# A change to a kernel

A Trainium2 kernel in raw Bass. Each change is traced through the code before it is run; then its result is given, and at the end why.

## The inputs

From the reference program:

~~~python
D_MODEL = 1024
BATCH = 1
SEQ = 256
DEPTH = 2
HEAD_DIM = 64
ROT_DIM = HEAD_DIM // 4
ROPE_THETA = 500000.0
EPS = 1e-6
Q_BLOCK = 128
A_HEADS = 4
IDX_HEADS = 8
IDX_DIM = 64
INDEX_TOPK = 256
B_HEADS = 4
MOBA_BLOCK = 256
MOBA_TOPK = 3
MOBA_Q_CHUNK = 16
C_HEADS = 4
C_VDIM = 2 * HEAD_DIM
D_FF = 2816
WIDTH_A = A_HEADS * HEAD_DIM
WIDTH_B = B_HEADS * HEAD_DIM
WIDTH_C = C_HEADS * C_VDIM
MIX_WIDTH = WIDTH_A + WIDTH_B + WIDTH_C
IN_SPLITS = (A_HEADS * HEAD_DIM, HEAD_DIM, HEAD_DIM, IDX_HEADS * IDX_DIM, IDX_DIM, IDX_HEADS,
             B_HEADS * HEAD_DIM, B_HEADS * HEAD_DIM, B_HEADS * HEAD_DIM,
             C_HEADS * 2 * HEAD_DIM, C_HEADS * 2 * HEAD_DIM, C_HEADS * C_VDIM,
             D_MODEL, D_MODEL, D_MODEL)
IN_WIDTH = sum(IN_SPLITS)
SSD_EXPAND = 2
SSD_D_INNER = SSD_EXPAND * D_MODEL
SSD_HEAD_DIM = 64
SSD_HEADS = SSD_D_INNER // SSD_HEAD_DIM
SSD_GROUPS = 4
SSD_HPG = SSD_HEADS // SSD_GROUPS
SSD_STATE = 128
SSD_CONV = 4
SSD_CHUNK = 128
def setup_inputs(seed=0):
    out = dict(first_inputs(seed))
    for name, value in second_inputs(seed + 1).items():
        if name != "x":
            out[name + "_2"] = value
    return out
def setup_inputs(seed=0):
    import zlib
    import numpy as np
    out = dict(_drawn_inputs(seed))
    spreads = {}
    factors = {'diff_subln_g': 3.215,
     'ln_ffn1_2': 5.673,
     'ln_mix_2': 3.231,
     'conv_b_2': 4.037,
     'ssd_norm_2': 19.364,
     'q_lora_norm_2': 8.0,
     'kv_lora_norm_2': 8.0,
     'q_norm_2': 8.0,
     'k_norm_2': 8.0,
     'ln_ffn2_2': 6.806,
     'd_skip_2': 8.0}
    for name, (base, spread) in spreads.items():
        noise = np.random.default_rng([zlib.crc32(name.encode()), seed]).standard_normal(out[name].shape)
        drawn = base * np.exp(spread * noise) if base else spread * noise
        out[name] = __import__('jax').numpy.asarray(drawn.astype(out[name].dtype))
    for name, factor in factors.items():
        out[name] = (out[name] * factor).astype(out[name].dtype)
    return out
~~~

## The kernel

This version passes the check below. Parts that the changes do not touch are left out, as marked.

~~~python
import math
import numpy as np
import concourse.bass as bass
from concourse import mybir
from contextlib import ExitStack
F32 = mybir.dt.float32
I32 = mybir.dt.int32
ALU = mybir.AluOpType
ACT = mybir.ActivationFunctionType
AX = mybir.AxisListType
P = 128
SEQ, D, DEPTH, FF = 256, 1024, 2, 2816
TT = SEQ // P
KD = D // P
# ... lines 15 to 19 left out
R32 = mybir.dt.float32r
HD = 64
I_H, C_H, CV, TOPK = 8, 4, 128, SEQ // 4
# ... lines 23 to 35 left out
KI2 = INNER // P
# ... lines 37 to 51 left out
def build_program(nc, t, out):
    ctx = ExitStack()
    with ctx:
        def sb(name, shape, dt=F32):
            return ctx.enter_context(nc.sbuf_tensor(name, shape, dt))
# ... lines 57 to 80 left out
        psum = ctx.enter_context(nc.psum_tensor("banks", [P, 8, 512], F32))
# ... lines 82 to 86 left out
        def place(name, at, *shape, dt=F32):
            assert at + int(np.prod(shape)) <= ARENA, (name, at)
            return nc.alloc_sbuf_tensor_at(name, [P, *shape], dt, offset=arena_at + 4 * at)
        landed = [sem(f"landed{i}") for i in range(RAW)]
        hi_made = sem("hi_made")
        lo_made = {"V": sem("lo_by_vector"), "G": sem("lo_by_gpsimd")}
        chunk_read = sem("chunk_read")
        filled = [sem(f"filled{i}") for i in range(8)]
        bank_read = [sem(f"bank_read{i}") for i in range(8)]
# ... lines 96 to 124 left out
        turned_high = sem("turned_high")
        act_vec = sem("act_vec")
        vec_act = sem("vec_act")
        KINDS = (0, 0, 1, 1)
# ... lines 129 to 144 left out
        class Banks:
# ... lines 146 to 155 left out
            def key(self, name):
                if name[0] == "<":
                    return self.layer - 1, name[1:]
                if name[0] == ">":
                    return self.layer + 1, name[1:]
                return self.layer, name
            def of(self, s, n):
                return s, n + sum(PER_LAYER[s][kind] for kind in KINDS[:self.layer])
            def begin(self, pe, name, pool="g", bank=None):
                if bank is None:
                    bank = self.next[pool] + (0 if pool == "g" else 4)
                    self.next[pool] = (self.next[pool] + 1) % 4
                if self.n[bank]:
                    pe.wait_ge(bank_read[bank], self.n[bank])
                self.n[bank] += 1
                assert self.key(name) not in self.at, name
                self.at[self.key(name)] = bank, self.n[bank], len(self.through)
                return psum[:, bank, :], filled[bank]
            def was_read(self, eng, name):
                eng.wait_ge(bank_read[self.at[self.key(name)][0]], self.at[self.key(name)][1])
            def was_filled(self, eng, name):
                eng.wait_ge(filled[self.at[self.key(name)][0]], self.at[self.key(name)][1])
# ... lines 178 to 188 left out
        def stream(sp, banks, chunks, extras, c0, c1):
            for c in range(c0, c1):
                for to, small, done in extras.get(c, ()):
                    sp.dma_start(to, small).then_inc(done, 16)
                src, kc, n = chunks[c]
                if c >= RAW:
                    sp.wait_ge(*banks.lo[c - RAW])
# ... lines 196 to 199 left out
        def second_parts(eng, banks, chunks, c):
            _, kc, n = chunks[c]
            eng.wait_ge(hi_made, c + 1)
            eng.tensor_tensor(w_lo[:, c % SPLIT, 0:kc * n], raw[:, c % RAW, 0:kc * n],
                              w_hi[:, c % SPLIT, 0:kc * n].bitcast(F32), ALU.subtract).then_inc(banks.lo[c][0], 1)
        def gpsimd_parts(pool, banks, chunks, c0, c1):
            for c in range(c0, c1):
                if banks.makers[c] == "G":
                    second_parts(pool, banks, chunks, c)
        class Split:
# ... lines 210 to 212 left out
            def upto(self, last):
                while self.c <= min(last, len(self.chunks) - 1):
                    c = self.c
                    _, kc, n = self.chunks[c]
                    if self.first:
                        self.eng.wait_ge(landed[c % RAW], self.banks.landed_at[c])
                        if c >= SPLIT:
                            self.eng.wait_ge(*self.banks.through[c - SPLIT])
                        self.eng.activation(w_hi[:, c % SPLIT, 0:kc * n], raw[:, c % RAW, 0:kc * n],
                                            ACT.Copy).then_inc(hi_made, 1)
                    elif self.banks.makers[c] == "V":
                        second_parts(self.eng, self.banks, self.chunks, c)
                    self.c += 1
            def read(self, name):
                bank, n, c = self.banks.at[self.banks.key(name)]
                self.upto(c + self.ahead)
                self.eng.wait_ge(filled[bank], n)
                return psum[:, bank, :], (bank_read[bank], n)
            def before(self, name):
                self.upto(self.banks.at[self.banks.key(name)][2] + self.ahead)
            def was_filled(self, name):
                self.before(name)
                self.banks.was_filled(self.eng, name)
            def was_read(self, name):
                self.before(name)
                self.banks.was_read(self.eng, name)
        def take(pe, banks, chunks):
            c = banks.chunks
            banks.chunks += 1
            _, kc, n = chunks[c]
            pe.wait_ge(*banks.lo[c])
# ... lines 244 to 250 left out
        def chunk_done(banks, mm, name):
            if name:
                bank, n, c = banks.at[banks.key(name)]
                mm.then_inc(filled[bank], 1)
# ... lines 255 to 260 left out
        def product(pe, banks, chunks, name, lhs, kt, ready=None, halves=False, between=None):
            k0 = 0
            while k0 < kt:
# ... lines 264 to 266 left out
                for i in range(TT):
# ... lines 268 to 273 left out
                    if i < TT - 1 and k0 + kc == kt:
                        bank = banks.at[banks.key(f"{name}.{i}")]
                        banks.at[banks.key(f"{name}.{i}")] = bank[0], bank[1], len(banks.through)
                        mm.then_inc(filled[bank[0]], 1)
# ... lines 278 to 284 left out
        def finish(steps):
            for _ in steps:
                pass
        def deep(pe, banks, chunks, name, lhs, kt, bank0=0, ready=None, between=None, mid=None, flip=0):
            bank = lambda half, i: bank0 + 2 * (half ^ flip) + i
            def part(chunk, k0, half):
# ... lines 291 to 294 left out
                for i in range(TT):
# ... lines 296 to 302 left out
                    if k0 + 2 == kt and (half, i) != (1, TT - 1):
                        at = banks.at[banks.key(f"{name}.{i}{half}")]
                        banks.at[banks.key(f"{name}.{i}{half}")] = at[0], at[1], len(banks.through)
                        mm.then_inc(filled[at[0]], 1)
# ... lines 307 to 323 left out
        def turn(pe, banks, name, tiles, pool="a", bank=None):
            ps, done = banks.begin(pe, name, pool, bank)
            for a, tile in enumerate(tiles):
                for i in range(TT):
                    n = tile(i).shape[1]
                    mm = pe.transpose(ps[0:n, a * SEQ + i * P:a * SEQ + (i + 1) * P], tile(i), ident)
            mm.then_inc(done, 1)
        def split_turned(sp_, v, name, hi, lo, k):
# ... lines 332 to 335 left out
            dve.tensor_tensor(o(lo), ps, o(hi).bitcast(F32), ALU.subtract).then_inc(read[0], 1)
        def norm_pe(pe, banks, n, update=None, js=range(4), ahead="", bank0=None):
            for j in js:
                if update and j % 2 == 0:
                    for i in range(TT):
                        banks.was_read(pe, f"{update}.{i}{j // 2}")
                turn(pe, banks, f"{ahead}hT{n}.{j}",
                     [lambda i, k=k: x[:, i, k * P:(k + 1) * P] for k in (2 * j, 2 * j + 1)],
                     bank=None if bank0 is None else bank0 + j)
        def high_turned(spa, name, hi, k, gain=None, first=False):
            if not first:
                spa.before(name)
            spa.banks.was_filled(spa.eng, name)
            ps = psum[:, spa.banks.at[spa.banks.key(name)][0], :]
            if gain is None:
                ins = spa.eng.activation(hi[:, k:k + 2, :].rearrange("p a b -> p (a b)"), ps, ACT.Copy)
            else:
                for a in range(2):
                    ins = spa.eng.activation(hi[:, k + a, :], ps[:, a * SEQ:(a + 1) * SEQ], ACT.Copy, scale=gain(k + a))
            ins.then_inc(turned_high, 1)
            spa.banks.highs += 1
            spa.banks.high_at[spa.banks.key(name)] = spa.banks.highs
        def low_turned(spv, name, hi, lo, k, gain=None):
            ps, read = spv.read(name)
            spv.eng.wait_ge(turned_high, spv.banks.high_at[spv.banks.key(name)])
            if gain is None:
                o = lambda d: d[:, k:k + 2, :].rearrange("p a b -> p (a b)")
                ins = spv.eng.tensor_tensor(o(lo), ps, o(hi).bitcast(F32), ALU.subtract)
            else:
                for a in range(2):
                    ins = spv.eng.scalar_tensor_tensor(lo[:, k + a, :], ps[:, a * SEQ:(a + 1) * SEQ], gain(k + a),
                                                       hi[:, k + a, :].bitcast(F32), ALU.mult, ALU.subtract)
            ins.then_inc(read[0], 1)
        def norm_act(spa, banks, n, gain, update=None, more=0):
# ... lines 370 to 383 left out
        def rsqrt_parts(v, ss, scale, out_, work):
# ... lines 385 to 389 left out
            for _ in range(3):
# ... lines 391 to 394 left out
        def rsqrt(v, ss, scale, out_, work):
            finish(rsqrt_parts(v, ss, scale, out_, work))
        rstd = stat[:, 2:4]
        def norm_dve(spv, v, banks, n, gain, update=None, factor=1.0, more=0):
# ... lines 399 to 404 stand in the diff
            rsqrt(v, stat[:, 0:2], 1.0 / D, rstd, (stat[:, 4:6], stat[:, 6:8]))
# ... lines 406 to 412 stand in the diff
            def ready(k):
                if k % 2 == 0:
                    banks.was_read(pe, f"hT{n}.{k // 2}")
            return ready
        FG = [(FF // 512 * 512, FF % 512)] + [(c0, 512) for c0 in range(0, FF - 511, 512)]
        act_hi = place("act_hi", 0, KF, SEQ, dt=R32)
        act_lo = place("act_lo", KF * SEQ, KF, SEQ, dt=R32)
        sg = place("sg", 2 * KF * SEQ, 2, TT, 512)
        act_tok = place("act_tok", 2 * KF * SEQ + 2048, 2, TT, 512)
        def ffn_chunks(gate, up, down, l, first):
            (g, gc), (u, uc) = gate, up
# ... lines 424 to 430 left out
        def ffn_pe(pe, banks, chunks, f, n, update=None, after=None, extra=None, hbank=None):
            h = (h_hi, h_lo)
            start_bank = 2 if f == 0 else 0
            banks.next["g"] = start_bank
            def up_name(j):
                return f"up{f}.{j}" if j else f"both{f}"
            def turn_acts(j):
                c0, width = FG[j]
                for q in range(width // 256):
                    if q == 0:
                        for i in range(TT):
                            banks.was_read(pe, f"{up_name(j)}.{i}")
# ... lines 443 to 448 stand in the diff
                    continue
# ... lines 450 to 457 stand in the diff
                elif k % 2 == 0:
                    banks.was_read(pe, f"actT{f}.0.0")
            down = deep(pe, banks, chunks, f"down{f}", (act_hi, act_lo), KF, ready=ready, between=after,
                        flip=0 if start_bank else 1)
            next(down)
            turn_acts(len(FG) - 1)
            finish(down)
        def ffn_act(spa, banks, f, n):
            act = spa.eng
            spa.before(f"hT{n}.3")
            act.wait_ge(*banks.of(rstd_made, n + 1))
            width = FG[0][1]
            for i in range(TT):
                ps, _ = spa.read(f"both{f}.{i}")
# ... lines 472 to 480 left out
        def ffn_dve(spv, v, banks, f, extra=None):
# ... lines 482 to 485 left out
            for j, (c0, width) in enumerate(FG):
                for i in range(TT):
                    if j:
                        ps, read = spv.read(f"up{f}.{j}.{i}")
                        spv.was_read(f"gate{f}.{j}.{i}")
# ... lines 491 to 495 left out
                    if j >= 2 and i == 0:
# ... lines 497 to 506 stand in the diff
        probs = place("probs", 20368, 2, 2, SEQ)
# ... lines 508 to 515 left out
        def scores_pe(pe, banks, s, step):
            for u, pairs in enumerate(step.maps):
                ps, done = banks.begin(pe, f"sc{s}.{u}", bank=4 + u)
# ... lines 519 to 521 left out
                mm.then_inc(done, 1)
        def turn_pe(pe, banks, s, step):
            if step.combined:
                pe.wait_ge(*banks.of(mixed_made, s + 1))
            else:
                pe.wait_ge(*banks.of(probs_made, s + 1))
            ps, done = banks.begin(pe, f"tp{s}", bank=6)
            for u in range(len(step.values)):
                for j in range(step.i + 1):
                    mm = pe.transpose(ps[:, u * SEQ + j * P:u * SEQ + (j + 1) * P],
                                      bufs.p[:, s % 2, u, j * P:(j + 1) * P], ident)
            mm.then_inc(done, 1)
        def values_pe(pe, banks, s, step):
            banks.was_read(pe, f"tp{s}")
            ps, done = banks.begin(pe, f"pv{s}", bank=7)
            for u, value in enumerate(step.values):
                for j in range(step.i + 1):
                    rhs = value(j)
                    n = rhs.shape[1]
                    mm = pe.matmul(ps[:, u * n:(u + 1) * n], bufs.pT[:, s % 2, u, j * P:(j + 1) * P], rhs,
                                   start=j == 0, stop=j == step.i)
            mm.then_inc(done, 1)
# ... lines 544 to 603 left out
        def copied(eng, to, ps, i, read):
            return eng.activation(to, ps, ACT.Copy, scale=rstd[:, i:i + 1]).then_inc(read[0], 1)
# ... lines 606 to 625 left out
        GATE_AT = (2, 3, 0, 1, 4, 5)
        Q_SCALE = {QA: (160, 5), QB: (170, 8), QC: (186, 8), KC: (202, 8)}
# ... lines 628 to 646 left out
        def q_scale(c0, i, h):
            at, nh = Q_SCALE[c0]
# ... lines 649 to 677 left out
        STEPS1 = 16
        def mix1_pe(pe, banks, chunks):
            h = (h_hi, h_lo)
            banks.next["g"] = 0
            gate_steps = [product(pe, banks, chunks, f"gg{j}", h, KD, halves=j >= 2) for j in range(6)]
            def main(j):
                finish(product(pe, banks, chunks, f"pj{j}", h, KD, h_ready(pe, banks, 1) if j == 0 else None,
                               between=(lambda: norm_pe(pe, banks, 1, "down0", (2, 3))) if j == 0 else None))
            def turn_qk(j, n, pool="a"):
                pe.wait_ge(*banks.of(laid, n))
                turn(pe, banks, f"tr{j}", QK[2 * j:2 * j + 2], pool)
            for j in range(3):
                main(j)
            for j in range(4):
                turn_qk(j, 1)
            main(3)
# ... lines 694 to 705 stand in the diff
            finish(gate_steps[0])
            finish(gate_steps[1])
            for j in (4, 5):
                banks.was_read(pe, f"tr{j}")
            steps = steps1()
            for s in range(STEPS1):
                if s in (4, 8):
                    for j in ((6, 8), (7, 9))[s == 8]:
                        banks.was_read(pe, f"tr{j}")
# ... lines 715 to 736 stand in the diff
            turn_o(3, 6)
            def ready(first):
                def wait(k):
                    if k % 2 == 0:
                        banks.was_read(pe, f"oT{(first + k) // 2}")
                return wait
            def turn_last():
                for s in range(STEPS1 - 4, STEPS1):
                    banks.was_read(pe, f"pv{s}")
                turn_o(0, 4)
            def turn_m(j, bank):
                pe.wait_ge(*banks.of(merged_half, j // 2 + 1))
                turn(pe, banks, f"mT{j}", [lambda i, k=k: merged_c[:, i, k * P:(k + 1) * P] for k in (2 * j, 2 * j + 1)],
                     bank=bank)
# ... lines 751 to 753 left out
            def ready_m(k):
                if k == 2:
                    turn_m(2, 0)
                    turn_m(3, 1)
# ... lines 758 to 764 stand in the diff
                        between=lambda: norm_pe(pe, banks, 2, "wo", (0, 1), bank0=4)))
        def mix1_act(spa, banks):
            act = spa.eng
            def main(j):
                c0, n = MG[j]
                for i in range(TT):
                    ps, read = spa.read(f"pj{j}.{i}")
                    copied(act, proj[:, i, c0:c0 + n], ps[:, 0:n], i, read)
# ... lines 773 to 776 left out
            def gate(j):
                at = 512 * GATE_AT[j]
                for i in range(TT):
                    ps, read = spa.read(f"gg{j}.{i}")
                    if j < 2:
                        act.activation(gates1[:, i, at:at + 512], ps, ACT.Sigmoid, scale=rstd[:, i:i + 1]).then_inc(read[0], 1)
                    else:
                        copied(act, gates1[:, i, at:at + 512], ps, i, read)
# ... lines 785 to 791 left out
            def value_squares(s, step):
                at = (s - 4) % 2 * C_H + (s - 4) // 2
                banks.was_read(act, f"pv{s}")
                act.activation(junk[:, at * CV:at * CV + CV], step.to[0], ACT.Square,
                               accum_out=c_squares[:, at:at + 1]).then_inc(squared, 1)
# ... lines 797 to 807 left out
            for i in range(TT):
# ... lines 809 to 815 left out
                main(4 + i)
                square(2 + i, 4 + i, (QC, KC)[i], 8)
            main(6)
            turned((4, 5))
            gate(0)
            gate(1)
            steps = steps1()
            for s in range(STEPS1 + 1):
                if s < STEPS1:
# ... lines 825 to 834 stand in the diff
                        value_squares(s - 2, steps[s - 2])
            high_turned(spa, "oT1", o_hi, 2)
            subg = lambda k: SUBG
            high_turned(spa, "oT2", o_hi, 4, subg)
            high_turned(spa, "oT3", o_hi, 6, subg)
            values_act(spa, banks, STEPS1 - 1, steps[STEPS1 - 1])
            high_turned(spa, "oT0", o_hi, 0)
# ... lines 842 to 850 left out
        def mix1_dve(spv, v, banks, m0):
            dve = spv.eng
            def lo(c):
                spv.upto(m0 + c)
# ... lines 855 to 898 left out
            for m, c0 in enumerate((KA, KI)):
                key = proj[:, :, c0:c0 + HD].unsqueeze(2).broadcast_to([P, TT, 2, HD])
# ... lines 901 to 947 left out
            steps = steps1()
# ... lines 949 to 1027 left out
        y_hi = place("y_hi", 0, KI2, SEQ, dt=R32)
        y_lo = place("y_lo", 10432, KI2, SEQ, dt=R32)
# ... lines 1030 to 1034 left out
        ys = place("ys", 22208, TT, D)
# ... lines 1036 to 1039 left out
        kT2 = place("kT2", 4096, 12, SEQ)
        probs2 = place("probs2", 0, 2, 2, SEQ)
        probsT2 = place("probsT2", 1024, 2, 2, SEQ)
        gates2 = place("gates2", 2048, TT, D)
        o2 = place("o2", 7872, TT, D)
        o2_hi = place("o2_hi", 0, KD, SEQ, dt=R32)
        o2_lo = place("o2_lo", 10432, KD, SEQ, dt=R32)
        m2 = place("m2", 12480, TT, D)
        m2_hi = place("m2_hi", 14528, KD, SEQ, dt=R32)
        m2_lo = place("m2_lo", 16576, KD, SEQ, dt=R32)
        QN, KN = vecs[:, 0:QKW], vecs[:, QKW:2 * QKW]
        DTB, ALOG, DSK = vecs[:, 384:416], vecs[:, 416:448], vecs[:, 448:480]
        both32 = lambda a: ssd_v[:, a:a + 64].rearrange("p (i h) -> p i h", i=TT)
# ... lines 1053 to 1066 left out
        STEPS2 = 8
# ... lines 1068 to 1111 left out
        def mix2_pe(pe, banks, chunks):
            h = (h_hi, h_lo)
            banks.next["g"] = 0
            ready = h_ready(pe, banks, 1)
# ... lines 1116 to 1124 left out
            def turn_x(g):
                pe.wait_ge(*banks.of(convolved, g + 3))
                for j in range(TT):
                    ps, done = banks.begin(pe, f"xs{g}{j}", "a")
                    for k in range(4):
                        mm = pe.transpose(ps[:, k * P:(k + 1) * P], xbcT[:, 4 * g + k, j * P:(j + 1) * P], ident)
                    mm.then_inc(done, 1)
            for p in range(6):
# ... lines 1133 to 1135 left out
                if p == 2:
                    pe.wait_ge(*banks.of(laid, 1))
                    ps, done = banks.begin(pe, "acum", "a")
                    for j in range(TT):
                        pe.matmul(ps[:, 32 * j:32 * j + 32], tri, dta[:, j, :], start=True, stop=True)
                    pe.matmul(ps[:, 64:96], ones[:, :], dta[:, 0, :], start=True, stop=True).then_inc(done, 1)
                if p == 4:
                    pe.wait_ge(*banks.of(convolved, 2))
                    for j in range(TT):
                        ps, done = banks.begin(pe, f"cb{j}", "a")
# ... lines 1146 to 1149 left out
                        mm.then_inc(done, 1)
                    ps, done = banks.begin(pe, "Bt", "a")
                    for g in range(GROUPS):
                        mm = pe.transpose(ps[:, g * P:(g + 1) * P], xbcT[:, 16 + g, 0:P], ident)
                    mm.then_inc(done, 1)
# ... lines 1155 to 1159 left out
            def state_of(g):
# ... lines 1161 to 1163 left out
                ps, done = banks.begin(pe, f"st{g}", "a")
                pe.matmul(ps, B_tok[:, g * P:(g + 1) * P], x_state[:, g % 2, :], start=True, stop=True).then_inc(done, 1)
            def off_of(g):
                banks.was_read(pe, f"st{g}")
                ps, done = banks.begin(pe, f"of{g}", "a")
                pe.matmul(ps, xbcT[:, 20 + g, P:SEQ], state[:, g % 2, :], start=True, stop=True).then_inc(done, 1)
# ... lines 1170 to 1188 left out
            for s in range(n + 2):
                if s < n:
                    g, j, hh = SCAN[s]
                    ps, done = banks.begin(pe, f"R{s}", bank=4 + s % 2)
# ... lines 1193 to 1196 left out
                    mm.then_inc(done, 1)
# ... lines 1198 to 1202 left out
                if s >= 2:
                    g, j, hh = SCAN[s - 2]
                    pe.wait_ge(*banks.of(maps_made, s - 1))
                    ps, done = banks.begin(pe, f"dg{s - 2}", bank=6 + s % 2)
# ... lines 1207 to 1210 left out
                    mm.then_inc(done, 1)
            def turn_y(qs):
                for q in qs:
                    pe.wait_ge(*banks.of(gated, q // 2 + 1))
                    turn(pe, banks, f"yT{q}", [lambda i, k=k: y[:, i, k * P:(k + 1) * P] for k in (2 * q, 2 * q + 1)])
            c = (c_hi, c_lo)
            for j in range(3):
                finish(product(pe, banks, chunks, f"uq{j}", c, 4))
                turn_y(range(2 * j, 2 * j + 2))
            turn_y((6, 7))
            for j in range(4):
# ... lines 1222 to 1228 stand in the diff
            for m, (buf, pes) in enumerate(((q2, q_pe), (kv2, k_pe))):
                step = QKW if m == 0 else 2 * P
                for p in range(4):
                    turn(pe, banks, f"qk{m}{p}", [lambda i, k=k: buf[:, i, k * step:k * step + P] for k in (2 * p, 2 * p + 1)])
                for p in range(2):
                    turn(pe, banks, f"qk{m}{4 + p}", [lambda i, k=k: pes[:, i, k * P:(k + 1) * P] for k in (2 * p, 2 * p + 1)])
            finish(so)
# ... lines 1236 to 1241 stand in the diff
                if s < STEPS2:
# ... lines 1243 to 1260 stand in the diff
                    turn_o(2)
                    turn_o(3)
                if k % 2 == 0:
                    banks.was_read(pe, f"oT{k // 2}")
            def turn_m(j):
                pe.wait_ge(*banks.of(merged_half, j // 2 + 1))
                turn(pe, banks, f"mT{j}", [lambda i, k=k: ys[:, i, k * P:(k + 1) * P] for k in (2 * j, 2 * j + 1)], bank=4 + j)
# ... lines 1268 to 1270 left out
            finish(deep(pe, banks, chunks, "ym", (o2_hi, o2_lo), KD, ready=ready_o, between=first_half))
            def ready_m(k):
                if k == 2:
                    turn_m(2)
                    turn_m(3)
                if k % 2 == 0:
# ... lines 1277 to 1283 stand in the diff
                act.wait_ge(*banks.of(conv_sums, j + 1))
                to = xbcT[:, 4 * XB[j]:4 * XB[j] + 4, :].rearrange("p a b -> p (a b)")
# ... lines 1286 to 1288 left out
            def narrow(i, name, c0, n):
                ps, read = spa.read(f"{name}.{i}")
                copied(act, tail[:, i, c0:c0 + n], ps[:, 0:n], i, read)
            narrow(0, "m0", 0, 512)
# ... lines 1293 to 1360 left out
            for j in range(3):
# ... lines 1362 to 1367 left out
                for q in (2 * j, 2 * j + 1):
                    high_turned(spa, f"yT{q}", y_hi, 2 * q, ssd_g)
            for q in (6, 7):
                high_turned(spa, f"yT{q}", y_hi, 2 * q, ssd_g)
# ... lines 1372 to 1376 left out
            for i in range(TT):
# ... lines 1378 to 1383 stand in the diff
            keys = lambda i: kv2[:, i, :].rearrange("p (h d) -> p h d", d=2 * P)[:, :, 0:NOPE]
# ... lines 1385 to 1387 left out
            for j in range(2):
                for i in range(TT):
                    ps, read = spa.read(f"gm{j}.{i}")
                    act.activation(ys[:, i, 512 * j:512 * j + 512], ps, ACT.Sigmoid, scale=rstd[:, i:i + 1]).then_inc(read[0], 1)
            for m, to in enumerate((qT2, kT2)):
                for p in range(6):
                    ps, read = spa.read(f"qk{m}{p}")
# ... lines 1395 to 1414 stand in the diff
            for i in range(TT):
                for j in (2, 3):
                    banks.was_read(act, f"gm{j}.{i}")
            for i in range(TT):
                act.activation(gates2[:, i, :], gates2[:, i, :], ACT.Sigmoid).then_inc(gates_done, 1)
            for j in range(4):
                high_turned(spa, f"mT{j}", m2_hi, 2 * j)
# ... lines 1422 to 1427 left out
        def mix2_dve(spv, v, banks, m0):
            dve = spv.eng
            def lo(c):
                spv.upto(m0 + c)
# ... lines 1432 to 1570 left out
            for j in range(3):
                ps, read = spv.read(f"uq{j}.1")
                v.link_read(dve.tensor_scalar(q2[:, 1, 512 * j:512 * j + 512], ps, rstd_q[:, 1:2], None, ALU.mult), read)
                lo((26, 27, 29)[j])
                for q in range(2 * j, 2 * j + 2):
                    low_turned(spv, f"yT{q}", y_hi, y_lo, 2 * q, ssd_g)
            for q in (6, 7):
                low_turned(spv, f"yT{q}", y_hi, y_lo, 2 * q, ssd_g)
            lo(32)
            dve.wait_ge(*banks.of(squares, 12))
            v.link(dve.tensor_reduce(stat[:, 142:144], stat[:, 144:152].rearrange("p (i a) -> p i a", i=TT), AX.X, ALU.add))
            rsqrt(v, stat[:, 142:144], 1.0 / INNER, rstd_y, (stat[:, 4:6], stat[:, 6:8]))
# ... lines 1583 to 1591 stand in the diff
            lo(35)
            rt = [tmp2[:, 512 * m:512 * m + 512].rearrange("p (i h d) -> p i h d", i=TT, d=32) for m in range(4)]
# ... lines 1594 to 1624 left out
            steps = steps2()
            for s in range(STEPS2 + 1):
                if s < STEPS2:
                    scores_dve(spv, v, banks, s, steps[s])
                if s >= 1:
                    mixed_dve(spv, v, s - 1, steps[s - 1])
            for j in range(4):
                low_turned(spv, f"oT{j}", o2_hi, o2_lo, 2 * j)
            for half in range(2):
                for i in range(TT):
                    ps, read = spv.read(f"ym.{i}{half}")
                    dve.wait_ge(*banks.of(gates_done, i + 1))
                    part = slice(512 * half, 512 * half + 512)
# ... lines 1638 to 1645 stand in the diff
        ang, turns, sn = ang[:, :], turns[:, :], sn[:, :]
        def rope_angles(dve, v):
            v.link(dve.memset(ones[:, :], 1.0))
            dve.wait_ge(io, 16 * 3)
            v.link(dve.memset(late_mask[:, 0:P], 0.0))
            v.link(dve.tensor_copy(late_mask[:, P:SEQ], cmask))
            v.link(dve.tensor_copy(posf[:, :, :], pos[:, :, :]))
            for i in range(TT):
                for m, (a0, n) in enumerate(((0, 8), (8, 32))):
                    v.link(dve.tensor_scalar(ang[:, i * 40 + a0:i * 40 + a0 + n],
                                             const[:, C_FREQ + a0:C_FREQ + a0 + n],
                                             posf[:, m, i:i + 1], None, ALU.mult))
            v.link(dve.tensor_scalar(turns, ang, 1.0 / (2 * math.pi), 12582912.0, ALU.mult, ALU.add))
            v.link(dve.tensor_scalar(turns, turns, 12582912.0, None, ALU.subtract))
            c1 = 6.28125
            c2 = float(np.round((2 * math.pi - c1) * 2 ** 21) / 2 ** 21)
            c3 = float(np.float32(2 * math.pi - c1 - c2))
            for c in (c1, c2, c3):
                v.link(dve.scalar_tensor_tensor(ang, turns, -c, ang, ALU.mult, ALU.add))
            dve.tensor_scalar(ang, ang, 3.1415925, -3.1415925, ALU.min, ALU.max).then_inc(rope_args, 1)
        def rope_tables(dve, v):
            dve.wait_ge(rope_sines, 2)
            v.link(dve.tensor_tensor(sn, sn, sn, ALU.mult))
            v.link(dve.tensor_scalar(rope[:, 0, :, :].rearrange("p a b -> p (a b)"), sn, -2.0, 1.0, ALU.mult, ALU.add))
        def gain(n):
            return lambda k: cols[:, 0, n * KD + k:n * KD + k + 1]
# ... lines 1672 to 1678 stand in the diff
        def gain_rows(L):
            l = slice(L % DEPTH, L % DEPTH + 1)
            if KINDS[L] == 0:
                return [(rows[0:24, 0, :], t["norm_g"][l].rearrange("o n (k p) -> (o n k) p", p=P), first_gains),
                        (rows[24:25, 0, :], t["diff_subln_g"][l], first_gains)]
            return [(rows[0:KD, 0, :], t["ln_ffn1_2"][l].rearrange("o (k p) -> (o k) p", p=P), first_gains)]
        chunks, makers, start, mixer_at, last_at, extras = [], [], [], [], [], {}
        for L in range(LAYERS):
            l = slice(L % DEPTH, L % DEPTH + 1)
            if KINDS[L] == 0:
# ... lines 1689 to 1703 left out
        banks = Banks(makers, landed_counts(chunks))
        def enter(L):
            banks.layer = L
            bufs.p, bufs.pT = ((probs, probsT), (probs2, probsT2))[KINDS[L]]
        with nc.Block() as block:
            @block.tensor
            def _(pe):
                enter(0)
                pe.wait_ge(const_in, 16)
                for half in range(2):
                    pe.wait_ge(x_in[half], 16)
                    norm_pe(pe, banks, 0, js=(2 * half, 2 * half + 1))
                def turn_gains(L, name):
                    n = N_GAINS[L]
# ... lines 1718 to 1743 stand in the diff
            def _(sp):
                sp.dma_start(const[:, 0:P], t["const"][:, 0:P]).then_inc(const_in, 16)
# ... lines 1746 to 1749 left out
                for to, src, done in gain_rows(0):
                    sp.dma_start(to, src).then_inc(done, 16)
# ... lines 1752 to 1755 left out
                for L in range(LAYERS):
                    enter(L)
                    stream(sp, banks, chunks, extras, max(start[L], 4), last_at[L] + 2)
                    if L < LAYERS - 1:
                        for name in ("gains0", "gains1") if KINDS[L] else ("<next_gains",) if L else ("gains",):
                            banks.was_filled(sp, name)
                        for to, src, done in gain_rows(L + 1):
                            sp.dma_start(to, src).then_inc(done, 16)
# ... lines 1764 to 1770 left out
                sp.wait_ge(io, 16 * 7)
            @block.gpsimd
# ... lines 1773 to 1782 stand in the diff
                for L in range(LAYERS):
                    enter(L)
                    banks.was_read(act, "<next_gains" if L else "gains")
# ... lines 1786 to 1791 left out
                    if KINDS[L] == 0:
                        norm_act(spa, banks, 1, gain(1), "down0")
                        mix1_act(spa, banks)
                        norm_act(spa, banks, 2, gain(2), "wo")
# ... lines 1796 to 1802 stand in the diff
            @block.vector
            def _(dve):
                v = Chain(dve, v_step)
                spv = Split(dve, banks, chunks, False)
                def gains_in(L, name):
                    n = N_GAINS[L]
                    ps, read = spv.read(name)
                    v.link_read(dve.tensor_copy(cols[:, 0, 0:n], ps[:, 0:n]), read)
                enter(0)
                gains_in(0, "gains")
# ... lines 1813 to 1825 stand in the diff
                        norm_dve(spv, v, banks, 2, gain(2), "wo", 1.0)
# ... lines 1827 to 1833 stand in the diff
def kernel(**inputs):
# ... lines 1835 to 1847 left out
~~~

## The check

Each version is built for the chip and then run in the instruction-level simulator with its race detector on. The run must end, and the outputs must be finite and agree with the reference within bounds. A version can fail by a data race, a semaphore race, a deadlock, NaN or inf, wrong values, a read of memory that it has not written, or a refusal by the build. The simulator fills memory that was never written with NaN and refuses most reads of bytes that still belong to an earlier tile. The race detector takes semaphore waits and drains, with what follows from them, as order. Queue order serves between TensorE's matmuls and transposes, except in the row-tile case below; on another engine it does not order a compute instruction's write after an earlier compute instruction's read, whatever the distance. It also counts as data races, when nothing orders them, two engines on one PSUM bank and 32-partition quadrant, reads included; two matmuls from different row tiles of one tiling mode into one bank and quadrant; and two Pool instructions in which different Q7 cores both read or both write the same 16 partitions, the cores being counted from each operand's start partition. A wait on an engine's compute instruction covers its earlier compute instructions. Most reads of SBUF or PSUM bytes last written under another tensor's name are refused, padding included.

## Change 1, to the kernel above

~~~diff
--- before.py
+++ after.py
@@ -399,6 +399,8 @@
             for half in range(2):
                 if update:
                     residual(spv, update, factor, half)
+                    if half:
+                        spv.upto(banks.at[banks.key(f"hT{n}.2")][2] + 2)
                 for j in (2 * half, 2 * half + 1):
                     low_turned(spv, f"hT{n}.{j}", h_hi, h_lo, 2 * j, gain)
             spv.eng.wait_ge(*banks.of(squares, 2 * (n + 1) + more))
@@ -406,7 +408,12 @@
             spv.eng.sem_inc(rstd_made, 1)
         def residual(spv, name, factor, half):
             for i in range(TT):
-                ps, read = spv.read(f"{name}.{i}{half}")
+                if half:
+                    spv.banks.was_filled(spv.eng, f"{name}.{i}{half}")
+                    bank, n, _ = spv.banks.at[spv.banks.key(f"{name}.{i}{half}")]
+                    ps, read = psum[:, bank, :], (bank_read[bank], n)
+                else:
+                    ps, read = spv.read(f"{name}.{i}{half}")
                 to = x[:, i, half * 512:half * 512 + 512]
                 spv.eng.scalar_tensor_tensor(to, ps, factor, to, ALU.mult, ALU.add).then_inc(read[0], 1)
         def h_ready(pe, banks, n):
@@ -443,6 +450,8 @@
                     turn(pe, banks, f"actT{f}.{j}.{q}",
                          [lambda i, k=k: act_tok[:, j % 2, i, k * P:(k + 1) * P] for k in (2 * q, 2 * q + 1)])
             for j in range(len(FG)):
+                if extra and j in extra:
+                    extra[j]()
                 if j == 0:
                     finish(product(pe, banks, chunks, up_name(0), h, KD, h_ready(pe, banks, n),
                                    between=(lambda: norm_pe(pe, banks, n, update, (2, 3), bank0=hbank)) if update else None))
@@ -450,8 +459,6 @@
                 finish(product(pe, banks, chunks, f"gate{f}.{j}", h, KD))
                 finish(product(pe, banks, chunks, up_name(j), h, KD))
                 turn_acts(j - 1)
-                if j == 2 and extra:
-                    extra()
             def ready(k):
                 if k % 2 == 0 and k < FG[0][0] // P:
                     banks.was_read(pe, f"actT{f}.{1 + k // 4}.{k % 4 // 2}")
@@ -497,10 +504,10 @@
                         banks.was_filled(dve, f"actT{f}.{j - 2}.{FG[j - 2][1] // 256 - 1}")
                     dve.scalar_tensor_tensor(act_tok[:, j % 2, i, 0:width], up, rstd[:, i:i + 1],
                                              sg[:, j % 2, i, 0:width], ALU.mult, ALU.mult).then_inc(read[0], 1)
+                if extra and j in extra:
+                    extra[j]()
                 if j:
                     parts_of(j - 1)
-                if j == 2 and extra:
-                    extra()
             parts_of(len(FG) - 1)
         def broadcast(row):
             return row.partition_broadcast(P)
@@ -694,12 +701,15 @@
             for j in range(4):
                 banks.was_read(pe, f"tr{j}")
             for i in range(TT):
+                steps = product(pe, banks, chunks, f"pj{4 + i}", h, KD, halves=True)
                 for p in range(4):
                     for u in range(2):
                         ps, done = banks.begin(pe, f"ix{i}{p}{u}", bank=4 + 2 * (p % 2) + u)
                         pe.matmul(ps[:, 0:(i + 1) * P], qk(4 + p, HD * u)[:, i * P:(i + 1) * P],
                                   qk(3, HD * u)[:, 0:(i + 1) * P], start=True, stop=True).then_inc(done, 1)
-                main(4 + i)
+                    if p:
+                        next(steps)
+                finish(steps)
             main(6)
             turn_qk(4, 2)
             turn_qk(5, 2)
@@ -715,22 +725,24 @@
                 scores_pe(pe, banks, s, steps[s])
                 if s % 4 < 3:
                     next(gate_steps[2 + s // 4])
-                else:
+                elif s < STEPS1 - 1:
                     finish(gate_steps[2 + s // 4])
                 if s in (2, 6):
                     for j in ((6, 8), (7, 9))[s == 6]:
                         turn_qk(j, 3, "g")
+                    banks.next["g"] ^= 2
                 if s >= 1:
                     turn_pe(pe, banks, s - 1, steps[s - 1])
                 if s >= 2:
                     values_pe(pe, banks, s - 2, steps[s - 2])
+            finish(gate_steps[5])
             def turn_o(j, bank):
                 turn(pe, banks, f"oT{j}", [lambda i, k=k: o1[:, i, k * P:(k + 1) * P] for k in (2 * j, 2 * j + 1)], bank=bank)
-            turn_pe(pe, banks, STEPS1 - 1, steps[STEPS1 - 1])
-            values_pe(pe, banks, STEPS1 - 2, steps[STEPS1 - 2])
             for s in range(4):
                 banks.was_read(pe, f"pv{s}")
             turn_o(1, 4)
+            turn_pe(pe, banks, STEPS1 - 1, steps[STEPS1 - 1])
+            values_pe(pe, banks, STEPS1 - 2, steps[STEPS1 - 2])
             pe.wait_ge(*banks.of(laid, 4))
             turn_o(2, 5)
             values_pe(pe, banks, STEPS1 - 1, steps[STEPS1 - 1])
@@ -758,7 +770,7 @@
                 if k % 2 == 0:
                     banks.was_read(pe, f"mT{k // 2}")
             o = lambda k: (o_hi[:, k:k + 4, :], o_lo[:, k:k + 4, :])
-            finish(deep(pe, banks, chunks, "yb", o(2), 2, 0, ready(2), mid=turn_last))
+            finish(deep(pe, banks, chunks, "yb", o(2), 2, 0, ready(2), mid=turn_last, flip=1))
             finish(deep(pe, banks, chunks, "ya", o(0), 2, 4, ready(0)))
             finish(deep(pe, banks, chunks, "yc", o(4), 4, 0, ready(4), between=first_half))
             finish(deep(pe, banks, chunks, "wo", (m_hi, m_lo), KD, 4, ready=ready_m,
@@ -825,10 +837,12 @@
                     probs_act(spa, s, steps[s])
                 if s in (2, 6):
                     turned(((6, 8), (7, 9))[s == 6])
-                if s % 4 == 3:
+                if s % 4 == 3 and s < STEPS1 - 1:
                     gate(2 + s // 4)
                 if s >= 1:
                     turned_act(spa, banks, s - 1, steps[s - 1])
+                if s == STEPS1 - 1:
+                    gate(5)
                 if s >= 2:
                     values_act(spa, banks, s - 2, steps[s - 2])
                     if steps[s - 2].combined:
@@ -1222,7 +1236,7 @@
                 finish(product(pe, banks, chunks, f"kv{j}", (c_hi[:, 4:6, :], c_lo[:, 4:6, :]), 2))
             for j in range(2):
                 finish(product(pe, banks, chunks, f"gm{j}", h, KD))
-            so = deep(pe, banks, chunks, "so", (y_hi, y_lo), KI2, ready=lambda k: banks.was_read(pe, f"yT{k // 2}"))
+            so = deep(pe, banks, chunks, "so", (y_hi, y_lo), KI2, ready=lambda k: banks.was_read(pe, f"yT{k // 2}"), flip=1)
             for _ in range(5):
                 next(so)
             pe.wait_ge(*banks.of(laid, 2))
@@ -1236,6 +1250,10 @@
             for m in range(2):
                 for p in range(6):
                     banks.was_read(pe, f"qk{m}{p}")
+            def turn_o(j):
+                for s in (2 * j, 2 * j + 1):
+                    banks.was_read(pe, f"pv{s}")
+                turn(pe, banks, f"oT{j}", [lambda i, k=k: o2[:, i, k * P:(k + 1) * P] for k in (2 * j, 2 * j + 1)], bank=4 + j)
             steps = steps2()
             gate_steps = [product(pe, banks, chunks, f"gm{j}", h, KD, halves=True) for j in range(2, 4)]
             for s in range(STEPS2 + 1):
@@ -1243,18 +1261,16 @@
                     scores_pe(pe, banks, s, steps[s])
                     if s % 4 < 3:
                         next(gate_steps[s // 4])
-                    else:
+                    elif s < STEPS2 - 1:
                         finish(gate_steps[s // 4])
+                if s == STEPS2:
+                    finish(gate_steps[1])
+                    turn_o(0)
+                    turn_o(1)
                 if s >= 1:
                     turn_pe(pe, banks, s - 1, steps[s - 1])
                 if s >= 2:
                     values_pe(pe, banks, s - 2, steps[s - 2])
-            def turn_o(j):
-                for s in (2 * j, 2 * j + 1):
-                    banks.was_read(pe, f"pv{s}")
-                turn(pe, banks, f"oT{j}", [lambda i, k=k: o2[:, i, k * P:(k + 1) * P] for k in (2 * j, 2 * j + 1)], bank=4 + j)
-            turn_o(0)
-            turn_o(1)
             values_pe(pe, banks, STEPS2 - 1, steps[STEPS2 - 1])
             def ready_o(k):
                 if k == 2:
@@ -1277,7 +1293,7 @@
                     banks.was_read(pe, f"mT{k // 2}")
             finish(deep(pe, banks, chunks, "wo", (m2_hi, m2_lo), KD, ready=ready_m,
                         between=lambda: norm_pe(pe, banks, 2, "wo", (0, 1))))
-        def mix2_act(spa, banks):
+        def mix2_act(spa, banks, m0):
             act = spa.eng
             def silu(j):
                 spa.before(f"xbT{j}.1")
@@ -1378,6 +1394,7 @@
                 for m in range(3):
                     spa.was_read(f"uq{m}.{i}")
                 act.activation(tmp2[:, QKW * MH * i:QKW * MH * (i + 1)], q2[:, i, :], ACT.Square).then_inc(squared, 1)
+                spa.upto(m0 + 33 + i)
             for i in range(TT):
                 for j in range(4):
                     spa.was_read(f"kv{j}.{i}")
@@ -1395,20 +1412,24 @@
                     act.activation(to[:, 2 * p:2 * p + 2, :].rearrange("p a b -> p (a b)"), ps, ACT.Copy,
                                    scale=qk_g if m == 0 and p < 4 else 1.0).then_inc(read[0], 1)
             steps = steps2()
+            def gate(j):
+                for i in range(TT):
+                    ps, read = spa.read(f"gm{2 + j}.{i}")
+                    copied(act, gates2[:, i, 512 * j:512 * j + 512], ps, i, read)
             for s in range(STEPS2 + 1):
                 if s < STEPS2:
                     probs_act(spa, s, steps[s])
-                    if s % 4 == 3:
-                        j = s // 4
-                        for i in range(TT):
-                            ps, read = spa.read(f"gm{2 + j}.{i}")
-                            copied(act, gates2[:, i, 512 * j:512 * j + 512], ps, i, read)
+                    if s == 3:
+                        gate(0)
+                if s == STEPS2:
+                    high_turned(spa, "oT0", o2_hi, 0)
+                    high_turned(spa, "oT1", o2_hi, 2)
                 if s >= 1:
                     turned_act(spa, banks, s - 1, steps[s - 1])
+                if s == STEPS2 - 1:
+                    gate(1)
                 if s >= 2:
                     values_act(spa, banks, s - 2, steps[s - 2])
-            high_turned(spa, "oT0", o2_hi, 0)
-            high_turned(spa, "oT1", o2_hi, 2)
             values_act(spa, banks, STEPS2 - 1, steps[STEPS2 - 1])
             high_turned(spa, "oT2", o2_hi, 4)
             high_turned(spa, "oT3", o2_hi, 6)
@@ -1583,9 +1604,10 @@
             Q = q2[:, :, :].rearrange("p i (h d) -> p i h d", d=QKW)
             pair = lambda ap: ap.rearrange("p (i h) -> p i h", i=TT)
             area = lambda m: pair(stat[:, 32 + 32 * m:48 + 32 * m])
+            lo(33)
             dve.wait_ge(*banks.of(squared, 6))
             v.link(dve.tensor_reduce(pair(q_rs), tmp2[:, :].rearrange("p (i h d) -> p i h d", i=TT, d=QKW), AX.X, ALU.add))
-            lo(33)
+            lo(34)
             rsqrt(v, pair(q_rs), 1.0 / QKW, pair(q_rs), (area(1), area(2)))
             Qr = Q[:, :, :, NOPE:]
             v.link(dve.tensor_tensor(Qr, Qr, spread(QR, MH, ROPE2), ALU.mult))
@@ -1638,8 +1660,8 @@
                     v.link_read(dve.tensor_tensor(m2[:, i, part], ps, gates2[:, i, part], ALU.mult), read)
                     v.link(dve.tensor_tensor(ys[:, i, part], ys[:, i, part], m2[:, i, part], ALU.add))
                 dve.sem_inc(merged_half, 1)
-            for j in range(4):
-                low_turned(spv, f"mT{j}", m2_hi, m2_lo, 2 * j)
+                for j in (2 * half, 2 * half + 1):
+                    low_turned(spv, f"mT{j}", m2_hi, m2_lo, 2 * j)
         ang = place("ang", 20000, TT * 40)
         turns = place("turns", 20096, TT * 40)
         sn = place("sn", 20192, TT * 40)
@@ -1672,7 +1694,7 @@
         def ffn_makers(chunks):
             return ["GV"[c > 1 and c % 2 == 0] for c in range(len(chunks))]
         def mixer_makers(chunks):
-            return ["V"] * len(chunks)
+            return ["GV"[c != 1] for c in range(len(chunks))]
         LAYERS = 2 * DEPTH
         N_GAINS = (25, 25, KD, KD)
         GAINS_IN = (32, 64, 80, 96)
@@ -1718,26 +1740,25 @@
                     pe.wait_ge(first_gains, GAINS_IN[L])
                     ps, done = banks.begin(pe, name, "a" if L else "g")
                     pe.transpose(ps[:, 0:n], rows[0:n, 0, :], ident[0:n, 0:n]).then_inc(done, 1)
-                def early():
+                def turn_rows():
                     pe.wait_ge(*banks.of(params, 16 * 9))
                     for m, n in enumerate((120, 48)):
-                        ps, done = banks.begin(pe, f"gains{m}", bank=4 + m)
+                        ps, done = banks.begin(pe, f"gains{m}", "a")
                         pe.transpose(ps[:, 0:n], rows[0:n, m, :], ident[0:n, 0:n]).then_inc(done, 1)
-                    norm_pe(pe, banks, 1, "down0", (0, 1))
                 turn_gains(0, "gains")
                 for L in range(LAYERS):
                     enter(L)
                     update = "<down1" if L else None
                     last = L == LAYERS - 1
+                    ffn_pe(pe, banks, chunks, 0, 0, update, after=lambda: norm_pe(pe, banks, 1, "down0", (0, 1)),
+                           extra={5: turn_rows} if KINDS[L] else None)
                     if KINDS[L] == 0:
-                        ffn_pe(pe, banks, chunks, 0, 0, update, after=lambda: norm_pe(pe, banks, 1, "down0", (0, 1)))
                         mix1_pe(pe, banks, chunks)
                     else:
-                        ffn_pe(pe, banks, chunks, 0, 0, update, after=early)
                         mix2_pe(pe, banks, chunks)
                     ffn_pe(pe, banks, chunks, 1, 2, "wo",
                            after=(lambda: None) if last else (lambda: norm_pe(pe, banks, 0, "down1", (0, 1), ">")),
-                           extra=None if last else (lambda: turn_gains(L + 1, "next_gains")),
+                           extra=None if last else {3: lambda: turn_gains(L + 1, "next_gains")},
                            hbank=None if KINDS[L] else 4)
                 assert banks.chunks == len(chunks)
             @block.sync
@@ -1773,10 +1794,10 @@
             def _(pool):
                 for L in range(LAYERS):
                     enter(L)
-                    gpsimd_parts(pool, banks, chunks, start[L], mixer_at[L])
+                    gpsimd_parts(pool, banks, chunks, start[L], mixer_at[L] + 2)
                     if KINDS[L] == 0:
                         mix1_pool(pool, banks)
-                    gpsimd_parts(pool, banks, chunks, mixer_at[L], start[L + 1])
+                    gpsimd_parts(pool, banks, chunks, mixer_at[L] + 2, start[L + 1])
             @block.scalar
             def _(act):
                 spa = Split(act, banks, chunks, True)
@@ -1796,7 +1817,7 @@
                     else:
                         spa.was_read("gains0")
                         norm_act(spa, banks, 1, gain(1), "down0")
-                        mix2_act(spa, banks)
+                        mix2_act(spa, banks, mixer_at[L])
                         norm_act(spa, banks, 2, gain(2), "wo", 8)
                     ffn_act(spa, banks, 1, 2)
                 spa.upto(len(chunks))
@@ -1813,13 +1834,13 @@
                 for L in range(LAYERS):
                     enter(L)
                     norm_dve(spv, v, banks, 0, gain(0), "<down1" if L else None, 0.5)
-                    ffn_dve(spv, v, banks, 0, None if L else (lambda: rope_angles(dve, v)))
-                    if L == 0:
-                        rope_tables(dve, v)
-                    if KINDS[L]:
+                    def rows_in():
                         for m, n in enumerate((120, 48)):
                             ps, read = spv.read(f"gains{m}")
                             v.link_read(dve.tensor_copy(cols[:, m, 0:n], ps[:, 0:n]), read)
+                    ffn_dve(spv, v, banks, 0, {5: rows_in} if KINDS[L] else None if L else {2: lambda: rope_angles(dve, v)})
+                    if L == 0:
+                        rope_tables(dve, v)
                     norm_dve(spv, v, banks, 1, gain(1), "down0", 0.5)
                     if KINDS[L] == 0:
                         mix1_dve(spv, v, banks, mixer_at[L])
@@ -1827,7 +1848,7 @@
                     else:
                         mix2_dve(spv, v, banks, mixer_at[L])
                         norm_dve(spv, v, banks, 2, gain(2), "wo", 1.0, 8)
-                    ffn_dve(spv, v, banks, 1, None if L == LAYERS - 1 else (lambda: gains_in(L + 1, "next_gains")))
+                    ffn_dve(spv, v, banks, 1, None if L == LAYERS - 1 else {3: lambda: gains_in(L + 1, "next_gains")})
                 for half in range(2):
                     residual(spv, "down1", 0.5, half)
                 spv.upto(len(chunks))
~~~

### Trace

1. Hunks, in order.
- `norm_dve` and `residual`: half 1 waits on `filled` without a prior `upto`; `upto(hT{n}.2 + 2)` is added.
- FFN PE and DVE: `extra` becomes a dictionary of hooks, run before `parts_of(j - 1)` on DVE.
- mix1 PE: `pj4` and `pj5` interleave with `ix` in banks 4-7. Gate 5 ends later, `next["g"] ^= 2` is added, `turn_o(1, 4)` moves ahead of `tp15`, and `yb` is flipped.
- mix1 ACT: `gate(5)` follows `turned_act(14)`.
- mix2 PE: `so` is flipped. `turn_o(0)` and `turn_o(1)` move ahead of `turn_pe(7)`, in banks 4 and 5.
- mix2 ACT: `upto(m0 + 33 + i)` is added, the gates are delayed, and `high_turned` of `oT0` and `oT1` moves ahead of `turned_act(7)`.
- mix2 DVE: `lo(33)` and `lo(34)` move, and `low_turned(mT…)` runs per half.
- Mixer chunk 1 goes to GpSimd. `gains0` and `gains1` are turned in pool "a" inside FFN 0.

2. Residual. Can half 1 wait for a product whose low parts DVE has not made? In a norm, half 0 reads with `upto(c + ahead)`, and `low_turned` of `hT{n}.0` and `.1` advance further before half 1. The value of `ahead` and the tail order of `deep` are left out, so a cycle cannot be shown. The later lookup of `hT{n}.2` resolves, since `norm_pe` for js (2, 3) registers it in the current layer.

3. FFN hooks. `FG` has 6 entries, j = 0..5. At j = 3, PE turns `next_gains` right after `turn_acts(1)`, the same queue place as the old hook at j = 2. DVE reads up3, then the gains, then `parts_of(2)`. At j = 5, PE order is actT3, gains0, gains1, gate5, up5, actT4. DVE finished `parts_of(3)` at j = 4, then reads up5, gains and actT4. No bank of pool "a" waits on a read that DVE performs only afterwards. The place of the parameter DMAs in `extras` is left out.

4. GpSimd chunk. `"GV"[c != 1]` gives G only for mixer chunk 1, and the pool loop now reaches `mixer_at[L] + 2` before `mix1_pool`. It waits `hi_made >= c + 1`, and the high part itself waited for the slot's old consumer. The w_lo slot is covered by that chain.

5. mix1 banks. From 0, pj0..pj6 take 01, 23, 01, 23, 01, 23, 01. gg0 takes 23, gg1 01, gg2 23. tr6 and tr8 take 0 and 1, leaving next = 2, and the XOR gives 0. gg3 takes 01 at s = 4, after the wait on those turns. tr7 and tr9 take 2 and 3 at s = 6, after ACT's gate(2) at s = 3. The XOR gives 2, gg4 takes 23 and gg5 01. Every reuse has a `bank_read` wait whose reader comes earlier.

6. mix1 tail. PE issues sc15, tp14, pv13, the rest of gg5, oT1, tp15, pv14. ACT does probs 15, tp14, gate(5), pv13, tp15, pv14 and then high of oT1. The ACT write of oT1's high part comes after `turned_act(15)`, which waits for tp15 filled. Whatever `o_hi` overlaps, the transposes of step 15 are past by then.

7. mix2 tail. For STEPS2 = 8, trip s = 1 runs `turn_pe(0)`, which reads `bufs.p[:, 0]`; trip 4 runs `turn_pe(3)` on slot 1. In the last trip, s = 8, PE runs `finish(gate_steps[1])`, `turn_o(0)`, `turn_o(1)` and only then `turn_pe(pe, banks, 7, steps[7])`. It reads `bufs.p[:, 7 % 2, u, ...]`, slot 1 of `probs2`.

ACT in the same trip runs `high_turned(spa, "oT0", o2_hi, 0)`, `high_turned(spa, "oT1", o2_hi, 2)`, then `turned_act` for step 7. Does `o2_hi` touch step 7's maps?

8. Addresses in fp32 words of the arena. `probs2 = place("probs2", 0, 2, 2, SEQ)` covers 0..1023: slot 0 is 0..511 and slot 1 is 512..1023. `o2_hi = place("o2_hi", 0, KD, SEQ)` covers 0..2047. oT0 writes `o2_hi[:, 0:2, :]`, words 0..511. oT1 writes `o2_hi[:, 2:4, :]`, words 512..1023. That is exactly slot 1, the maps of step 7.

9. What could order ACT's write of oT1 against PE's tp7 read? `high_turned` does `spa.before(name)` and `was_filled` on oT1's bank 5. That fill is attached to oT1's last transpose, issued before tp7, so it covers earlier TensorE work only. `spa.before` waits on `landed` and on chunks recorded at oT1, which also precede tp7. ACT's wait for tp7 filled stands in `turned_act`, after the write. Nothing printed makes PE's tp7 precede it.

Is the reverse order present? PE waits `mixed_made` or `probs_made` for step 8, not `turned_high`, before tp7. The maps of step 7 would then meet ACT's write to the same words.

The old order closed this: tp7 was issued in the loop before `turn_o(0)`, so the fill of oT0 covered it.

10. For oT0, words 0..511 hold step 6's maps. tp6 was issued in trip 7, before oT0, so its fill covers that read. Only oT1 is exposed. `probsT2` at 1024..2047 is not touched by oT0 or oT1; oT2 and oT3 still follow pv7.

11. Remaining places. `low_turned(mT0)` and `mT1` write `m2_lo`, 16576 to 17599; `o2_lo` ends at 12480 and `m2_hi` at 16576, so the PE operands of ym are untouched. ACT's sigmoids stand before high of mT0 and do not await `m2_lo`. DVE's `lo(33)` needs a high part that ACT makes, with no return wait on `lo(33)` among the printed lines.

12. Weighing. The fault of steps 7 to 9 lies in every kind-1 layer and is independent of the hidden `ahead` values. ACT writes words 512..1023 while TensorE's tp7 read of the same words is unordered with it. Wrong values could follow on some schedules, but the missing order is there on every schedule. The forecast is a data race between the oT1 high part and `probs2` slot 1.

Verdict before the run: it fails with a data race (chance of passing: 4 in 100).

### Result

The version failed with a data race.

~~~text
RaceCondition: Single-core race (core 0)
WRITE(o2_hi_103) without proper synchronization with prior op READ(probs2_99) which is PE instruction #7811, but this WRITE is only synchronized with PE instructions through #7810.
Prior Instruction I-9296 :  PE Matmult wait:S[bank_read6]>=100 out=[dt.float32@banks_set+3072:[[4096, 128], [1, 128]]] in=[dt.float32@const_set:[[552, 128], [1, 128]], dt.float32@probs2_99_set+512:[[1024, 128], [1, 128]]] start_tensor_calc=True stop_tensor_calc=True is_transpose=True tile_size=(128, 128) tile_position=(0, 0) 
Current Instruction I-17989 : ACT Activation wait:S[filled5]>=105 out=[dt.float32r@o2_hi_103_set+512:[[2048, 128], [1, 512]]] in=[dt.float32@banks_set+2560:[[4096, 128], [1, 512]], 0, 1, 0] func=ActivationFunctionType.Copy  update:S[turned_high]++1
~~~

## Trying a fix

Steps 7 to 9 found this fault. `o2_hi_103_set+512` is ACT's oT1 write. `probs2_99_set+512` is slot 1, read by PE #7811, a transpose of `tp7` into bank 6. ACT's `filled5>=105` reaches #7810 only. The oT1 write must follow the `tp7` wait in `turned_act`.

~~~diff
--- before.py
+++ after.py
@@ -1424,9 +1424,10 @@
                 if s == STEPS2:
                     high_turned(spa, "oT0", o2_hi, 0)
-                    high_turned(spa, "oT1", o2_hi, 2)
                 if s >= 1:
                     turned_act(spa, banks, s - 1, steps[s - 1])
                 if s == STEPS2 - 1:
                     gate(1)
+                elif s == STEPS2:
+                    high_turned(spa, "oT1", o2_hi, 2)
                 if s >= 2:
                     values_act(spa, banks, s - 2, steps[s - 2])
~~~

In trip 8 ACT now waits for tp7's fill in `turned_act` before it writes words 512 to 1023. That fill covers PE's reads. The `turned_high` counts keep their order, and PE's tp7 waits on no read of oT1, so no cycle appears. oT0 touches only slot 0, already read by tp6. The remaining risk is a second fault hidden by the first, such as the new `upto` calls or unprinted buffers. Chance of passing: 85 in 100.

The patched version passed the check.

The pass confirms that waiting for tp7's fill before the oT1 copy closes the race; the patched version was not run on a chip. The body of `turned_act` is left out, so that it holds this wait is inferred from its place and from the pass. The patch cures the fault. It gives up only ACT's oT1 copy ahead of `turned_act` of step 7, and keeps PE's order and the early oT0 copy. Issuing `turn_pe(7)` before `turn_o(1)` is another place to mend, untried. The change's other hunks were not tested alone.

## Why change 1 failed

The deciding rule comes from the message and the check text: a wait covers an engine's instructions only up to the awaited one. Before the change, tp7 preceded `turn_o(0)` on PE, so the fill that ACT awaited covered it. A chip is exposed too: the Trainium skill's architecture page calls unsynchronised access to the same memory by two engines a real hazard.

The trace in hindsight. The forecast was right, and steps 7 to 9 decided it.

Step 9 has a false phrase: PE waits "`mixed_made` or `probs_made` for step 8". The call is `banks.of(probs_made, s + 1)` with s = 7, so the count within the layer is 8 but the step is 7; steps run 0 to 7. Step 1 says that in mix2 ACT "the gates are delayed"; only `gate(1)` is, to after `turned_act` of step 6, while `gate(0)` stays where it was at s = 3. It also says that `lo(33)` and `lo(34)` move; in the diff only `lo(33)` moves, and `lo(34)` is a new call at its old place.

Steps 2 and 3 left `ahead`, `deep`'s tail and `extras` open. The patched version keeps those edits and passed, which settles them for this check.

To carry over. When a transpose group and its evacuation are moved ahead of an earlier step on both engines, compare the arena words of the evacuation's destination with the buffers which that overtaken step still reads. The awaited fill no longer covers that step.
